# A change to a kernel

A Trainium2 kernel in raw Bass. Each change is traced through the code before it is run; then its result is given, and at the end why.

## The inputs

From the reference program:

~~~python
D_MODEL = 1024
BATCH = 1
SEQ = 256
DEPTH = 2
DEC_BATCH = 8
DEC_SEQ = 8
PAST_LEN = 2048
PAGE_SIZE = 128
HEAD_DIM = 64
ROT_DIM = HEAD_DIM // 4
ROPE_THETA = 500000.0
DIL_PAIRS = ((128, 1), (512, 4), (2048, 16))
N_GROUPS_A = 3
HEADS_PER_GROUP_A = 4
A_OUT = HEADS_PER_GROUP_A * HEAD_DIM
N_HEADS_B = 8
N_KV_B = 2
GQA_B = N_HEADS_B // N_KV_B
WINDOW_B = 128
B_Q = N_HEADS_B * HEAD_DIM
B_KV = N_KV_B * HEAD_DIM
IN_COLS = N_GROUPS_A * 3 * A_OUT + B_Q + 2 * B_KV + 2 * D_MODEL
D_FF = ((8 * D_MODEL // 3 + 127) // 128) * 128
BLK = 128
NORM_EPS = 1e-6
NEG = -1e30
SCALE = HEAD_DIM ** -0.5
kernel_name = "hybrid_dilated_sinkgqa_macaron_decode_step"
_drawn_inputs = setup_inputs
def setup_inputs(seed: int = 0) -> dict:
    key = jax.random.key(seed)
    ks = iter(jax.random.split(key, 24))
    f32 = jnp.float32
    def nrm(shape, scale):
        return jax.random.normal(next(ks), shape, f32) * scale
    def gain(shape):
        return 1.0 + 0.05 * jax.random.normal(next(ks), shape, f32)
    inp = {}
    inp["x_prompt"] = nrm((BATCH, SEQ, D_MODEL), 1.0)
    inp["x_sample"] = nrm((DEC_BATCH, DEC_SEQ, D_MODEL), 1.0)
    inp["cache_a1"] = nrm((DEPTH, DEC_BATCH, min(DIL_PAIRS[0][0], PAST_LEN), 2, HEADS_PER_GROUP_A, HEAD_DIM), 1.0)
    inp["cache_a2"] = nrm((DEPTH, DEC_BATCH, min(DIL_PAIRS[1][0], PAST_LEN), 2, HEADS_PER_GROUP_A, HEAD_DIM), 1.0)
    inp["cache_a3"] = nrm((DEPTH, DEC_BATCH, min(DIL_PAIRS[2][0], PAST_LEN), 2, HEADS_PER_GROUP_A, HEAD_DIM), 1.0)
    inp["cache_b"] = nrm((DEPTH, DEC_BATCH, min(WINDOW_B, PAST_LEN), 2, N_KV_B, HEAD_DIM), 1.0)
    inp["norm_ffn1"] = gain((DEPTH, D_MODEL))
    inp["ffn1_gate"] = nrm((DEPTH, D_MODEL, D_FF), D_MODEL ** -0.5)
    inp["ffn1_up"] = nrm((DEPTH, D_MODEL, D_FF), D_MODEL ** -0.5)
    inp["ffn1_down"] = nrm((DEPTH, D_FF, D_MODEL), D_FF ** -0.5)
    inp["norm_mix"] = gain((DEPTH, D_MODEL))
    inp["w_in"] = nrm((DEPTH, D_MODEL, IN_COLS), D_MODEL ** -0.5)
    inp["sinks"] = nrm((DEPTH, N_HEADS_B), 0.5)
    inp["w_branch_a"] = nrm((DEPTH, A_OUT, D_MODEL), A_OUT ** -0.5)
    inp["w_branch_b"] = nrm((DEPTH, B_Q, D_MODEL), B_Q ** -0.5)
    inp["w_out"] = nrm((DEPTH, D_MODEL, D_MODEL), D_MODEL ** -0.5)
    inp["norm_ffn2"] = gain((DEPTH, D_MODEL))
    inp["ffn2_gate"] = nrm((DEPTH, D_MODEL, D_FF), D_MODEL ** -0.5)
    inp["ffn2_up"] = nrm((DEPTH, D_MODEL, D_FF), D_MODEL ** -0.5)
    inp["ffn2_down"] = nrm((DEPTH, D_FF, D_MODEL), D_FF ** -0.5)
    inp["norm_final"] = gain((D_MODEL,))
    return inp
def setup_inputs(seed=0):
    import zlib
    import numpy as np
    out = dict(_drawn_inputs(seed))
    spreads = {}
    factors = {'sinks': 8.0}
    for name, (base, spread) in spreads.items():
        noise = np.random.default_rng([zlib.crc32(name.encode()), seed]).standard_normal(out[name].shape)
        drawn = base * np.exp(spread * noise) if base else spread * noise
        out[name] = __import__('jax').numpy.asarray(drawn.astype(out[name].dtype))
    for name, factor in factors.items():
        out[name] = (out[name] * factor).astype(out[name].dtype)
    return out
~~~

## The kernel

This version passes the check below. Parts that the changes do not touch are left out, as marked.

~~~python
from contextlib import ExitStack
import numpy as np
import concourse.bass as bass
from concourse import mybir
F32 = mybir.dt.float32
F32R = mybir.dt.float32r
ALU = mybir.AluOpType
ACT = mybir.ActivationFunctionType
P = 128
DEPTH = 2
D = 1024
SEQ = 256
NB, NT = 8, 8
TOK = SEQ + NB * NT
HD = 64
KD = D // P
F = ((8 * D // 3 + 127) // 128) * 128
KF = F // P
DILS = ((128, 1), (512, 4), (2048, 16))
NG = len(DILS)
SCALE = HD ** -0.5
EPS = 1e-6
NEG = -1e30
HALF = 32
CT = 13
WIN = 128
UT = 8
RAW = 4
RING = 4
DN_TILES = (6, 5, 6, 5)
DN_K0 = (0, 6, 11, 17)
BR_TILES = 6
W_OUT_AHEAD = 6
N_IN = 40
U_GU = (0, 132)
U_DN = (44, 176)
U_IN, U_BR, U_WO = 76, 116, 124
NU = 208
LOADS = (("x", 0), ("a", 0), ("x", 1), ("a", 1), ("x", 2), ("b", 0), ("x", 3), ("b", 1), ("w", 2), ("w", 3))
XPARTS = 4
LOAD_AFTER = {("b", 0): 0, ("b", 1): 1, ("w", 2): 2}
YPARTS = ((0, 3), (3, 5), (5, 7), (7, 8))
HALF_UNIT = UT // 2 * P
START_RUNS = ((0, (0, 1)), (0, (2, 3)), (1, (0, 1, 2, 3)), (0, (4, 5)), (1, (4, 5)), (0, (6, 7)), (1, (6, 7)))
WARM = 20
TILE_C = 80
R_GU, R_DN = (0, 68), (44, 112)
R_BR, R_WO = 52, 60
NR = 120
COLS = [("q", _g, _c) for _c in range(2) for _g in range(NG)]
# ... lines 51 to 55 left out
KV_UNITS = [u for u, c in enumerate(COLS) if c[0] in "kv"]
K_UNITS = [u for u in KV_UNITS if COLS[u][0] == "k"]
QK_UNITS = [u for u, c in enumerate(COLS) if c[0] in "qk"]
G_UNITS = [u for u, c in enumerate(COLS) if c[0] in ("ga", "gb")]
def qk_slot(kind, g, c):
    if g == 3:
        return 0 if kind == "k" else 1 + c
    return (5 if kind == "q" else 11) + 2 * g + c
def v_slot(g, c):
    return 6 if g == 3 else 2 * g + c
ITEMS = [("A", 0, 0), ("A", 0, 1), ("A", 1, 0), ("A", 1, 1), ("SA", 0, 0), ("SA", 1, 0)]
ITEMS += [("B", _c, _t) for _c in range(2) for _t in range(2)] + [("SB", 0, 0)]
NI = len(ITEMS)
SA0 = ITEMS.index(("SA", 0, 0))
SINKED = [i for i, _i in enumerate(ITEMS) if _i[0] in ("B", "SB")]
KV_RING = 5
KST = 3
T1 = 3
QK_GATES, QK_GATE0 = 12, 5
ROWS_LATER = 3
N_KV = 4 * CT
K_FULL = (0, CT, CT + 1)
N_QM = CT + 2
BLOCKS = (((0, 0), (0, 1), (1, 0), (2, 0)), ((1, 1), (2, 1), (0, 0), (0, 1)))
NBK = 4
def tokens(parity):
    return slice(parity, SEQ, 2)
BEATS = {10: "S0", 12: "T0 S1", 15: "T1 O0 S2", 18: "T2 O1 S3", 21: "T3 O2 S4", 24: "T4 O3 S5",
         26: "T5 O4 S6", 28: "T6 O5 S7", 30: "T7 O6 S8", 32: "T8 O7 S9", 34: "T9 O8 S10", 36: "T10 O9", 38: "O10"}
TILES = {10: 4, 12: 4, 15: 5, 18: 5, 21: 4, 23: 4, 26: 4, 28: 4, 30: 5, 32: 4, 34: 4, 36: 5}
FILL_Q = 6
# ... lines 87 to 110 left out
        for _ in range(TILES.get(u, 0)):
# ... lines 112 to 125 left out
INNER_ROWS = {}
STEPS = mixer_steps()
OUT_ORDER = [n for _k, n in STEPS if _k == "W"]
S_EVENTS = [n for _k, n in STEPS if _k == "S" and ITEMS[n][0] != "SA"]
T_EVENTS = [n for _k, n in STEPS if _k == "T"]
assert len(OUT_ORDER) == NI and len([_k for _k, _n in STEPS if _k in "KV"]) == N_KV
def before(kind, step):
    return sum(k == kind for k, _ in STEPS[:STEPS.index(step)])
def cache_load_places():
    at, last = {}, 0
    for kind, n in STEPS:
        if kind == "U":
            last = n
        if kind in ("K", "V"):
            at[n] = last
    return [8 + n for n in range(KV_RING)] + [min(at[n - KV_RING] + 7, 55) for n in range(KV_RING, N_KV)]
KV_PLACE = cache_load_places()
C_COS, C_SIN = 0, TOK
C_MA = 2 * TOK
C_MB = C_MA + NG * SEQ
C_SA = C_MB + SEQ
N_SA = NG * (P + HALF)
C_SB = C_SA + N_SA
N_SB = P + HALF
C_ID = C_SB + N_SB
N_C = C_ID + P
def constants():
# ... lines 153 to 156 left out
    pos = np.concatenate([np.arange(SEQ), np.tile(2048 + np.arange(NT), NB)]).astype(np.float32)
# ... lines 158 to 184 left out
BK_KV = 2
BK_ROWS = 6
BK_S = 3
BK_T = 5
BK_O = 7
BK_DN = 4
BK_WO = 5
BK_BR = ((3, 4), (0, 1))
def build(nc, a):
    ctx = ExitStack()
    with ctx:
        def sb(name, shape, dt=F32, where=ctx):
            return where.enter_context(nc.sbuf_tensor(name, shape, dt))
        def sem(name):
            return ctx.enter_context(nc.semaphore(name))
        const = sb("const", [P, N_C])
        ones = sb("ones", [P, P])
# ... lines 202 to 210 left out
        rms = sb("rms", [P, TOK])
        rinv = sb("rinv", [P, TOK])
        raw = sb("raw", [P, RAW, UT * P])
        whi = sb("whi", [P, RING, UT * P], F32R)
        wlo = sb("wlo", [P, RING, UT * P], F32R)
# ... lines 216 to 252 left out
            mhi = sb("mhi", [P, KD, TOK], F32R, out_mem)
            mlo = sb("mlo", [P, KD, TOK], F32R, out_mem)
            ma = sb("ma", [P, 2, TOK], F32, out_mem)
            mb = sb("mb", [P, 2, TOK], F32, out_mem)
        qm = qm_mem[:, 0:4 * N_QM * 6 * NT].rearrange("p (b j n) -> p b j n", b=4, j=N_QM)
        sh = sq[:, 0, :]
        sq0, xg = wide, wide
        pm = qm_mem[:, :].rearrange("p (f b i n) -> p f b i n", f=2, b=4, i=CT)
        ps = ctx.enter_context(nc.psum_tensor("ps", [P, 8, 512], F32))
# ... lines 262 to 269 left out
        spread = sem("spread")
# ... lines 271 to 273 left out
        whi_done = sem("whi_done")
        wlo_done = sem("wlo_done")
        unit_used = sem("unit_used")
        taken = sem("taken")
# ... lines 278 to 281 left out
        xhi_done = sem("xhi_done")
# ... lines 283 to 318 left out
        s_pts = sem("s_pts")
        s_new = sem("s_new")
        s_pv = sem("s_pv")
        s_ohi = sem("s_ohi")
        s_olo = sem("s_olo")
        mab_done = sem("mab_done")
        mhi_done = sem("mhi_done")
        mlo_done = sem("mlo_done")
        y_done = sem("y_done")
        copy_out = sem("copy_out")
        y_out = sem("y_out")
        block = ctx.enter_context(nc.Block())
        ident = const[:, C_ID:C_ID + P]
        def at(v):
            return bass.ds(v, 1)
        def plain(eng):
            eng.sem_inc(passed, 1)
        def gate(k):
            return qk[:, QK_GATE0 + k, :] if k < QK_GATES else gate_mem[:, k - QK_GATES, :]
        def segments(i):
            kind, _, t = ITEMS[i]
            return {"B": (P * (t + 1), 4), "A": (NBK * P, 2), "SB": (N_SB, 4), "SA": (N_SA, 1)}[kind]
        def segment(i, s):
            w = segments(i)[0]
            return e[:, s * w:(s + 1) * w]
        def out_place(i, o):
            kind, c, t = ITEMS[i]
            if kind == "B":
                return (o[:, 2 + 2 * c:4 + 2 * c, t * P:(t + 1) * P],
                        ps[:, BK_O, 0:2 * P].rearrange("p (c n) -> p c n", c=2))
            if kind == "A":
                return o[:, c, tokens(t)], ps[:, BK_O, 0:P]
            return (o[:, 2:6, SEQ:TOK].rearrange("p c (b n) -> p b c n", b=NB),
                    ps[:, BK_O, 0:2 * P].rearrange("p (b c n) -> p b c n", b=NB, c=4))
        def out_halves(half, hh, o):
            r = slice(HD * hh, HD * (hh + 1))
            s0 = SEQ + HALF * half
            src = ps[r, BK_O, 0:2 * (P + 2 * NT)].rearrange("p (c n) -> p c n", c=2)[:, :, 0:P]
            src = src.rearrange("p c (b x) -> p c b x", b=4)[:, :, :, NT * hh:NT * (hh + 1)]
            return o[r, 0:2, s0:s0 + HALF].rearrange("p c (b n) -> p c b n", b=4), src
        def skips_first_rows(u):
            kind, g, _ = COLS[u]
            return kind == "k" and g in (0, 3)
        def new_rows(g, c):
            return vnew[HALF * g:HALF * (g + 1), :, c * P:(c + 1) * P] if g < NG else vnb[:, :, :]
        def new_place(first, count):
            return BK_T + 1, slice(first * P, (first + count) * P)
        def score_wait(eng, L, i):
            eng.wait_ge(s_scores, L * len(S_EVENTS) + S_EVENTS.index(i) + 1)
        def transposed(i):
            return T_EVENTS.index(i) + 1
        def wait_item_out(eng, L, i):
            eng.wait_ge(s_pv, L * NI + OUT_ORDER.index(i) + 1)
        def k_stores(s):
            return len(K_UNITS[s::KST])
        def kvc_wait(eng, L, n):
            s = n % KV_RING
            per_layer = (N_KV - s + KV_RING - 1) // KV_RING
            eng.wait_ge(kvc_in[s], (L * per_layer + n // KV_RING + 1) * 16)
        def strided(ap, offset, dims):
            return bass.AP(tensor=ap.tensor, offset=ap.offset + offset, ap=[list(ap.ap[0])] + [list(d) for d in dims])
        @block.sync
        def _(sp):
# ... lines 382 to 390 left out
            def load_at(L, base, i, step, s, src, tiles):
                sp.wait_ge(wlo_done, L * NU + i * step + base + s + 1)
                sp.dma_start(raw[:, (base + s) % RAW, 0:tiles * P], src).then_inc(raw_in[(base + s) % RAW], 16)
            def one(ap):
                return ap.rearrange("o p n -> (o p) n")
            def ffn_loads(L, f):
                wg, wu, wd = (a[f"ffn{f + 1}_{k}"] for k in ("gate", "up", "down"))
                def group(i, copy):
                    for s in range(4):
                        w = (wg, wu)[s % 2]
                        load_at(L, U_GU[f], i, 4, s, one(w[at(L * KF + 2 * i + s // 2), :, :]), UT)
                        if copy is not None:
                            rows = slice(s * P // 4, (s + 1) * P // 4)
                            sp.dma_start(one(big_o[at(L), at(copy), f, rows, :].rearrange("l b k n -> (l b) k n")),
                                         one(big[at(L), at(copy), f, rows, :].rearrange("l b k n -> (l b) k n")))\
                                .then_inc(copy_out, 16)
# ... lines 407 to 494 left out
            def vpre_b(L):
                return a["vcache_b"][at(L), :, :, :].rearrange("l p b f -> (l p) b f")
            for part, n in LOADS:
# ... lines 498 to 502 left out
                else:
                    w = (a["ffn1_gate"], a["ffn1_up"])[n % 2]
                    cols = {"a": slice(0, HALF_UNIT), "b": slice(HALF_UNIT, UT * P), "w": slice(0, UT * P)}[part]
                    sp.dma_start(raw[:, n, cols], w[n // 2, :, cols]).then_inc(half_in[n] if part == "a" else raw_in[n], 16)
            for L in range(DEPTH):
                ffn_loads(L, 0)
# ... lines 509 to 511 left out
                mixer_loads(L)
                ffn_loads(L, 1)
            for part in YPARTS:
                m = slice(*part)
                sp.wait_ge(y_done, m.stop)
                sp.dma_start(a["y"][:, m, :], x[:, m, :]).then_inc(y_out, 16)
            sp.wait_ge(y_out, 16 * len(YPARTS))
            sp.wait_ge(copy_out, 16 * DEPTH * (4 * 2 * NB + 2 * KD + 4 * 2))
            sp.wait_ge(v_out, DEPTH * 7 * 48)
            for n in range(KST):
                sp.wait_ge(kst_out[n], DEPTH * k_stores(n) * 32)
        @block.tensor
        def _(pe):
            def product(out, slot, tile, hi, lo, first, last):
                w0, w1 = (w[:, slot, tile * P:(tile + 1) * P] for w in (whi, wlo))
                pe.matmul(out, w0, hi, start=first, stop=False)
                pe.matmul(out, w0, lo, start=False, stop=False)
                return pe.matmul(out, w1, hi, start=False, stop=last)
            def sum_squares(n):
                pe.wait_ge(ssq_done, (n + 1) * (KD + 1))
                pe.matmul(ps[:, BK_O, 0:TOK], ones[:, :], ssq[:, :], start=True, stop=True).then_inc(ms_ready, 1)
            def first_units(L, base, norm, bank):
                outs = []
                for s in range(2):
                    pe.wait_ge(wlo_done, L * NU + base + s + RAW + 1)
                    outs.append(bank(s))
                    for k in range(KD - 1):
# ... lines 539 to 562 left out
                def gate_up(i, units):
                    for s in units:
                        pe.wait_ge(wlo_done, L * NU + i * 4 + U_GU[f] + s + RAW + 1)
                        pe.wait_ge(taken, L * NR + i * 4 + R_GU[f] + s + 1)
                        for k in range(KD):
                            mm = product(ps[:, s, 0:TOK], s, k, xhi[:, k, :], xlo[:, k, :], k == 0, k == KD - 1)
                        mm.then_inc(unit_used, 1)
                def unit_by_halves(s):
                    for k in range(KD):
                        if k == 0:
                            pe.wait_ge(half_lo, s + 1)
                        elif k == KD // 2:
                            pe.wait_ge(wlo_done, RAW + s + 1)
                        mm = product(ps[:, s, 0:TOK], s, k, xhi[:, k, :], xlo[:, k, :], k == 0, k == KD - 1)
                    mm.then_inc(unit_used, 1)
                def first_gate_up(s):
                    pe.wait_ge(taken, L * NR + R_GU[f] + s + 1)
                    return ps[:, s, 0:TOK]
                def down(i, first):
                    for o in range(2):
                        pe.wait_ge(taken, L * NR + i * 2 + R_DN[f] + o + RING - 1)
                        for s in range(4):
                            pe.wait_ge(wlo_done, L * NU + i * 8 + U_DN[f] + 4 * o + s + RAW + 1)
                            for n in range(DN_TILES[s]):
                                k = DN_K0[s] + n
                                if first and o == 0:
                                    pe.wait_ge(actlo_done, L * 2 * KF + f * KF + 2 + k + 1)
                                mm = product(ps[:, BK_DN + o, 0:TOK], s, n, act_hi[:, k, :], act_lo[:, k, :],
                                             k == 0, k == KF - 1)
                            mm.then_inc(unit_used, 1)
# ... lines 593 to 606 left out
            def mixer_products(L):
# ... lines 608 to 729 left out
                    def q(b, j, c):
                        return qm[:, b, j, 2 * NT * c:2 * NT * c + HALF]
# ... lines 732 to 755 left out
                def cached_values(n):
                    half, i = divmod(n - 2 * CT, CT)
                    kvc_wait(pe, L, n)
                    if half == 1 and i == 0:
                        pe.wait_ge(osb_done, L * 2 + 1)
                    for b in range(4):
                        mm = pe.matmul(ps[HALF * b:HALF * (b + 1), BK_KV, 2 * P * half:2 * P * (half + 1)],
                                       pm[:, half, b, i, :],
                                       kvc[:, n % KV_RING, 2 * P * b:2 * P * (b + 1)],
                                       start=False, stop=i == CT - 1, skip_group_check=True)
                    mm.then_inc(kvc_used, 1)
                def output_rows(i):
                    pe.wait_ge(osb_done, L * 2 + ITEMS[i][1] + 1)
                    pe.wait_ge(s_olo, L * NI + OUT_ORDER.index(i))
                    for c in range(2):
                        mm = pe.transpose(ps[:, BK_O, c * P:(c + 1) * P], osb[:, c * P:(c + 1) * P], ident)
                    mm.then_inc(s_pv, 1)
# ... lines 773 to 794 left out
                for kind, n in STEPS:
                    if kind == "U" and n == 0:
                        first_units(L, U_IN, L * 3 + 1, lambda s: ps[:, s, 0:TOK])
                    elif kind == "U" and n > 1:
                        pe.wait_ge(wlo_done, L * NU + U_IN + n + RAW + 1)
                        pe.wait_ge(zs_done, L * N_IN + n - 1)
                        for k in range(KD):
# ... lines 802 to 817 left out
                for m in range(KD):
                    ba, bb = BK_BR[m % 2]
                    pe.wait_ge(wlo_done, L * NU + U_BR + m + RAW + 1)
                    if m == 0:
                        pe.wait_ge(s_olo, L * NI + NI)
                        pe.wait_ge(s_masked, L * NI + NI)
                    else:
                        if m == 1:
                            pe.wait_ge(zs_done, L * N_IN + N_IN)
                        pe.wait_ge(taken, L * NR + R_BR + m + RING - 1)
                    for k in range(BR_TILES):
                        out = ps[:, ba if k < 2 else bb, 0:TOK]
                        mm = product(out, m % RING, k, ohi[:, k, :], olo[:, k, :], k in (0, 2), k in (1, 5))
                    mm.then_inc(unit_used, 1)
                def w_out(m, ks):
                    for k in ks:
                        mm = product(ps[:, BK_WO + m % 2, 0:TOK], m % RING, k, mhi[:, k, :], mlo[:, k, :],
                                     k == 0, k == KD - 1)
                    return mm
                for m in range(KD):
                    if m != 1:
                        pe.wait_ge(wlo_done, L * NU + U_WO + m + RAW + 1)
                    if m >= 2:
                        pe.wait_ge(taken, L * NR + R_WO + m + RING - 1)
                        w_out(m, range(KD)).then_inc(unit_used, 1)
                    if m == 0:
                        for o in range(2):
                            pe.wait_ge(wlo_done, L * NU + U_WO + o + RAW + 1)
                            for k in range(W_OUT_AHEAD):
                                pe.wait_ge(mlo_done, L * KD + k + 1)
                                w_out(o, (k,))
                        for k in range(W_OUT_AHEAD, KD):
                            pe.wait_ge(mlo_done, L * KD + k + 1)
                            for o in range(2):
                                mm = w_out(o, (k,))
                                if k == KD - 1:
                                    mm.then_inc(unit_used, 1)
            pe.wait_ge(set_up, 2)
            for _ in range(WARM):
# ... lines 857 to 860 left out
                ffn_products(L, 1)
            last = 3 * DEPTH
            pe.wait_ge(ssq_done, last * (KD + 1) + KD)
            for c in range(TOK // TILE_C):
                pe.matmul(ps[0:TILE_C, BK_O, c:c + 1], ssq[:, c * TILE_C:(c + 1) * TILE_C], ones[:, 0:1],
                          start=c == 0, stop=False, skip_group_check=True)
            pe.wait_ge(sq_done, (last + 1) * KD)
            for c in range(TOK // TILE_C):
                mm = pe.matmul(ps[0:TILE_C, BK_O, c:c + 1], sq[:, (KD - 1) % 2, c * TILE_C:(c + 1) * TILE_C],
                               ones[:, 0:1], start=False, stop=c == TOK // TILE_C - 1, skip_group_check=True)
            mm.then_inc(ms_ready, 1)
            pe.wait_ge(diag_done, 1)
            pe.matmul(ps[:, BK_S, 0:TOK], ones[0:TILE_C, :], diag[0:TILE_C, :], start=True, stop=True).then_inc(spread, 1)
        @block.scalar
        def _(act):
            def round_unit(L, base, i, step, s, tiles):
                act.wait_ge(unit_used, L * NU + i * step + base + s + 1)
                act.wait_ge(raw_in[(base + s) % RAW], (L * (NU // RAW) + i * (step // RAW) + (base + s) // RAW + 1) * 16)
                nc.scalar.activation(whi[:, (base + s) % RING, 0:tiles * P], raw[:, (base + s) % RAW, 0:tiles * P],
                                     ACT.Copy).then_inc(whi_done, 1)
            def root(n):
                act.wait_ge(ms_ready, n + 1)
                nc.scalar.activation(rms[:, :], ps[:, BK_O, 0:TOK], ACT.Sqrt, bias=eps[:, :], scale=1.0 / D)\
                    .then_inc(rms_done, 1)
            def chunk(t, m):
                return t[:, m, :] if isinstance(m, int) else t[:, at(m), :].rearrange("p o n -> p (o n)")
            def gain(norm, m):
                if isinstance(norm, int) and isinstance(m, int):
                    return gains[:, norm, m:m + 1]
                g = gains[:, :, :].rearrange("p n k -> p (n k)")
                return g[:, at(norm * KD + m)]
            def round_x(norm, m, slot):
                nc.scalar.activation(chunk(xhi, m), chunk(x, m), ACT.Copy, scale=gain(norm, m)).then_inc(xhi_done, 1)
                act.wait_ge(ssq_done, norm * (KD + 1) + m)
                plain(act)
                nc.scalar.activation(sq[:, slot, :], chunk(x, m), ACT.Square).then_inc(sq_done, 1)
            def last_x(m, slot):
                norm = 3 * DEPTH
                act.wait_ge(ssq_done, norm * (KD + 1) + m)
                plain(act)
                nc.scalar.activation(sq[:, slot, :], chunk(x, m), ACT.Square).then_inc(sq_done, 1)
                nc.scalar.activation(chunk(xg, m), chunk(x, m), ACT.Copy, scale=gain(norm, m)).then_inc(xhi_done, 1)
            def ffn_act(L, f):
                def gate_up(i, first, tiles):
                    early = first and L == 0 and f == 0
                    if early:
                        round_unit(L, U_GU[f] + 4, i, 4, 0, tiles[0])
                    if first:
                        root(L * 3 + 2 * f)
                    for s in range(4):
                        if s % 2 == 0:
                            act.wait_ge(taken, L * NR + i * 4 + R_GU[f] + s + RING + 1)
                            nc.scalar.activation(gate_s[:, s // 2, :], gate_s[:, s // 2, :], ACT.Silu)\
                                .then_inc(silu_done, 1)
                        if not (early and s == 0):
                            round_unit(L, U_GU[f] + 4, i, 4, s, tiles[s])
                        if s % 2 == 1:
                            act.wait_ge(prod_done, L * 2 * KF + i * 2 + f * KF + s // 2 + 1)
                            j = i * 2 + s // 2
                            dst = act_hi[:, j, :] if isinstance(j, int) else \
                                act_hi[:, at(j), :].rearrange("p o n -> p (o n)")
                            nc.scalar.activation(dst, up_s[:, s // 2, :], ACT.Copy).then_inc(acthi_done, 1)
                def down(i, tail):
                    for o in range(2):
                        for s in range(4):
                            if not (o == 1 and tail == "end"):
                                round_unit(L, U_DN[f] + 4, i, 8, 4 * o + s,
                                           UT if o == 1 and tail == "next" else DN_TILES[s])
                        if o == 1 and tail == "end":
                            nc.scalar.activation(rms[:, 0:1], eps[:, :], ACT.Sqrt)
                        act.wait_ge(taken, L * NR + i * 2 + R_DN[f] + o + RING + 1)
                        if L == DEPTH - 1 and f == 1:
                            last_x(i * 2 + o, o)
                        else:
                            round_x(L * 3 + 1 + 2 * f, i * 2 + o, o)
# ... lines 936 to 942 left out
            def mixer_act(L):
                act.wait_ge(const_in, 32)
                for kind, n in STEPS:
# ... lines 946 to 1022 left out
                    elif kind == "E":
                        act.wait_ge(kvc_used, L * N_KV + CT)
                        nc.scalar.activation(sts[:, :], ps[:, BK_KV, 0:N_SA], ACT.Copy).then_inc(sts_done, 1)
                    elif kind == "Y":
                        act.wait_ge(kvc_used, L * N_KV + (3 + ITEMS[n][1]) * CT)
                        if ITEMS[n][1] == 1:
                            act.wait_ge(s_pv, L * NI + OUT_ORDER.index(SA0) + 1)
                        f0 = 2 * P * ITEMS[n][1]
                        nc.scalar.activation(osb[:, :], ps[:, BK_KV, f0:f0 + 2 * P], ACT.Copy).then_inc(osb_done, 1)
                    elif kind == "W":
                        act.wait_ge(s_pv, L * NI + OUT_ORDER.index(n) + 1)
# ... lines 1034 to 1037 left out
                        else:
                            to, src = out_place(n, ohi)
                            mm = nc.scalar.activation(to, src, ACT.Copy)
                        mm.then_inc(s_ohi, 1)
                for m in range(KD):
                    round_unit(L, U_BR + 4, 0, 0, m, BR_TILES if m < 4 else UT)
                    act.wait_ge(mab_done, L * KD + m + 1)
                    nc.scalar.activation(mhi[:, m, :], ma[:, m % 2, :], ACT.Copy).then_inc(mhi_done, 1)
                for m in range(KD):
                    round_unit(L, U_WO + 4, 0, 0, m, UT)
                    act.wait_ge(taken, L * NR + R_WO + m + RING + 1)
                    round_x(L * 3 + 2, m, m % 2)
            def start_half(s, b):
                cols = slice(b * HALF_UNIT, (b + 1) * HALF_UNIT)
                act.wait_ge(half_in[s] if s < 2 and b == 0 else raw_in[s], 16)
                nc.scalar.activation(whi[:, s, cols], raw[:, s, cols], ACT.Copy).then_inc(whi_done if b else half_hi, 1)
            act.dma_start(gains[:, :, :], a["gains"]).then_inc(gains_in, 16)
            act.wait_ge(set_up, 2)
            nc.scalar.activation(rms[:, 0:1], eps[:, :], ACT.Copy)
            act.wait_ge(gains_in, 16)
            for part in range(XPARTS):
                act.wait_ge(x_in[part], 16)
                for m in (2 * part, 2 * part + 1):
                    nc.scalar.activation(xhi[:, m, :], x[:, m, :], ACT.Copy, scale=gain(0, m)).then_inc(xhi_done, 1)
                start_half(part % 2, part // 2)
            start_half(2, 0)
# ... lines 1064 to 1070 left out
                ffn_act(L, 0)
                mixer_act(L)
                ffn_act(L, 1)
            act.wait_ge(ms_ready, 3 * DEPTH + 1)
            nc.scalar.activation(root_c[0:TILE_C, :], ps[0:TILE_C, BK_O, 0:TOK // TILE_C], ACT.Sqrt,
                                 bias=eps[0:TILE_C, :], scale=1.0 / D).then_inc(rms_done, 1)
        @block.vector
        def _(dve):
            def rest_unit(L, base, i, step, s, tiles):
                dve.wait_ge(whi_done, L * NU + i * step + base + s + 1)
                nc.vector.tensor_tensor(wlo[:, (base + s) % RING, 0:tiles * P], raw[:, (base + s) % RAW, 0:tiles * P],
                                        whi[:, (base + s) % RING, 0:tiles * P].bitcast(F32), ALU.subtract)\
                    .then_inc(wlo_done, 1)
            def chunk(t, m):
                return t[:, m, :] if isinstance(m, int) else t[:, at(m), :].rearrange("p o n -> p (o n)")
            def gain(norm, m):
                if isinstance(norm, int) and isinstance(m, int):
                    return gains[:, norm, m:m + 1]
                g = gains[:, :, :].rearrange("p n k -> p (n k)")
                return g[:, at(norm * KD + m)]
            def rest_x(norm, m):
                dve.wait_ge(xhi_done, norm * KD + m + 1)
                nc.vector.scalar_tensor_tensor(chunk(xlo, m), chunk(x, m), gain(norm, m), chunk(xhi, m).bitcast(F32),
                                               ALU.mult, ALU.subtract).then_inc(xs_ready, 1)
            def invert(n):
                dve.wait_ge(rms_done, n + 1)
                nc.vector.reciprocal(rinv[:, :], rms[:, :]).then_inc(rinv_ready, 1)
                dve.wait_ge(rinv_ready, n + 1)
            def add_to_x(L, bank, m, result, factor):
                nc.vector.scalar_tensor_tensor(chunk(x, m), ps[:, bank, 0:TOK], factor, chunk(x, m),
                                               ALU.mult, ALU.add).then_inc(taken, 1)
                dve.wait_ge(taken, L * NR + result + RING + 1)
            def ffn_vec(L, f):
                def gate_up(i, first, tiles):
                    early = first and L == 0 and f == 0
                    if early:
                        rest_unit(L, U_GU[f] + 4, i, 4, 0, tiles[0])
                    if first:
                        invert(L * 3 + 2 * f)
                    for s in range(4):
                        dve.wait_ge(unit_used, L * NU + i * 4 + U_GU[f] + s + RING + 1)
                        if s % 2 == 0:
                            dve.wait_ge(actlo_done, L * 2 * KF + i * 2 + f * KF + s // 2 + 1)
                        nc.vector.tensor_tensor((gate_s, up_s)[s % 2][:, s // 2, :], ps[:, s, 0:TOK], rinv[:, :],
                                                ALU.mult).then_inc(taken, 1)
                        if not (early and s == 0):
                            rest_unit(L, U_GU[f] + 4, i, 4, s, tiles[s])
                def down(i, tail):
                    norm = L * 3 + 1 + 2 * f
                    for o in range(2):
                        for s in range(4):
                            if s == 3:
                                dve.wait_ge(unit_used, L * NU + i * 8 + U_DN[f] + 4 * o + s + RING + 1)
                                add_to_x(L, BK_DN + o, i * 2 + o, i * 2 + R_DN[f] + o, 0.5)
                            if not (o == 1 and tail == "end"):
                                rest_unit(L, U_DN[f] + 4, i, 8, 4 * o + s,
                                          UT if o == 1 and tail == "next" else DN_TILES[s])
                        if norm < 3 * DEPTH:
                            rest_x(norm, i * 2 + o)
                gate_up(0, True, (UT,) * 4)
                with dve.Fori(1, KF // 2 - 1) as i:
                    gate_up(i, False, (UT,) * 4)
                gate_up(KF // 2 - 1, False, DN_TILES)
                with dve.Fori(0, KD // 2 - 1) as i:
                    down(i, "same")
                down(KD // 2 - 1, "end" if L == DEPTH - 1 and f == 1 else "next")
            def mixer_vec(L):
                dve.wait_ge(const_in, 32)
                def finish_gate(k):
                    dve.wait_ge(gtanh_done, L * 16 + k + 1)
                    nc.vector.tensor_scalar(gate(k), gate(k), 0.5, 0.5, ALU.mult, ALU.add)\
                        .then_inc(gate_ready, 1)
                shuffle = [p + 8 if p < 8 else p - 8 if p < 16 else p for p in range(32)]
                for kind, n in STEPS:
# ... lines 1145 to 1242 left out
                    elif kind == "N":
                        segs = segments(n)[1]
                        dve.wait_ge(s_exp, L * NI + n + 1)
                        if n in SINKED:
                            nc.vector.tensor_tensor(den[:, :], den[:, :], esk[:, :], ALU.add).then_inc(s_den, 1)
                            dve.wait_ge(s_den, L * len(SINKED) + SINKED.index(n) + 1)
                        nc.vector.reciprocal(rden[:, 0:segs], den[:, 0:segs]).then_inc(s_rden, 1)
                        dve.wait_ge(s_rden, L * NI + n + 1)
# ... lines 1251 to 1263 left out
                        mm.then_inc(s_olo, 1)
                for m in range(KD):
                    ba, bb = BK_BR[m % 2]
                    dve.wait_ge(unit_used, L * NU + U_BR + m + RING + 1)
                    dve.wait_ge(gate_ready, L * 16 + 2 * m + 2)
                    if m >= 2:
                        dve.wait_ge(mlo_done, L * KD + m - 1)
                    nc.vector.tensor_tensor(ma[:, m % 2, :], ps[:, ba, 0:TOK], gate(2 * m), ALU.mult)
                    nc.vector.tensor_tensor(mb[:, m % 2, :], ps[:, bb, 0:TOK], gate(2 * m + 1), ALU.mult)\
                        .then_inc(taken, 1)
                    rest_unit(L, U_BR + 4, 0, 0, m, BR_TILES if m < 4 else UT)
                for m in range(KD):
                    dve.wait_ge(unit_used, L * NU + U_WO + m + RING + 1)
                    add_to_x(L, BK_WO + m % 2, m, R_WO + m, 1.0)
                    rest_unit(L, U_WO + 4, 0, 0, m, UT)
                    rest_x(L * 3 + 2, m)
            dve.sem_inc(wlo_done, RAW)
            dve.sem_inc(unit_used, RING)
            dve.sem_inc(taken, RING)
            dve.sem_inc(actlo_done, 2)
            nc.vector.memset(ones[:, :], 1.0).then_inc(set_up, 1)
            nc.vector.memset(eps[:, :], EPS).then_inc(set_up, 1)
            def start_rest(s, b):
                cols = slice(b * HALF_UNIT, (b + 1) * HALF_UNIT)
                dve.wait_ge(whi_done if b else half_hi, s + 1)
                nc.vector.tensor_tensor(wlo[:, s, cols], raw[:, s, cols], whi[:, s, cols].bitcast(F32), ALU.subtract)\
                    .then_inc(wlo_done if b else half_lo, 1)
            dve.wait_ge(gains_in, 16)
            for part in range(XPARTS):
# ... lines 1293 to 1316 left out
            nc.vector.tensor_tensor(diag[0:TILE_C, :].rearrange("p (c n) -> p c n", c=n_c),
                                    strided(ident[0:TILE_C, 0:TILE_C], 0, ((0, n_c), (1, TILE_C))),
                                    strided(inv_c[0:TILE_C, :], 0, ((1, n_c), (0, TILE_C))), ALU.mult)\
                .then_inc(diag_done, 1)
            dve.wait_ge(spread, 1)
            dve.wait_ge(xhi_done, (3 * DEPTH + 1) * KD)
            for m0, m1 in YPARTS:
                m = slice(m0, m1)
                nc.vector.tensor_tensor(x[:, m, :], xg[:, m, :], strided(ps[:, BK_S, 0:TOK], 0, ((0, m1 - m0), (1, TOK))),
                                        ALU.mult).then_inc(y_done, m1 - m0)
        @block.gpsimd
        def _(pool):
            def chunk(t, m):
                return t[:, m, :] if isinstance(m, int) else t[:, at(m), :].rearrange("p o n -> p (o n)")
            def clear_squares(norm):
                pool.wait_ge(rinv_ready, norm)
                plain(pool)
                nc.gpsimd.memset(ssq[:, :], 0.0).then_inc(ssq_done, 1)
            def add_squares(norm, m, slot):
                pool.wait_ge(ssq_done, norm * (KD + 1) + m + 1)
                pool.wait_ge(sq_done, norm * KD + m + 1)
                nc.gpsimd.tensor_tensor(ssq[:, :], ssq[:, :], sq[:, slot, :], ALU.add).then_inc(ssq_done, 1)
            def ffn_pool(L, f):
                with pool.Fori(0, KF // 2) as i:
                    for q in range(2):
                        pool.wait_ge(silu_done, L * 2 * KF + i * 2 + f * KF + q + 1)
                        pool.wait_ge(taken, L * NR + i * 4 + R_GU[f] + 2 * q + 2 + RING)
                        nc.gpsimd.tensor_tensor(up_s[:, q, :], gate_s[:, q, :], up_s[:, q, :], ALU.mult)\
                            .then_inc(prod_done, 1)
                        pool.wait_ge(acthi_done, L * 2 * KF + i * 2 + f * KF + q + 1)
                        j = i * 2 + q
                        nc.gpsimd.tensor_tensor(chunk(act_lo, j), up_s[:, q, :], chunk(act_hi, j).bitcast(F32),
                                                ALU.subtract).then_inc(actlo_done, 1)
                norm = L * 3 + 1 + 2 * f
                clear_squares(norm)
                for i in range(KD // 2):
                    for o in range(2):
                        if not (norm == 3 * DEPTH and i == KD // 2 - 1 and o == 1):
                            add_squares(norm, i * 2 + o, o)
            def mixer_pool(L):
                pool.wait_ge(unit_used, L * NU + RING + U_IN)
                plain(pool)
                nc.gpsimd.memset(qm[:, :, :, :], 0.0).then_inc(qm_zero, 1)
                pool.wait_ge(tabs_ready, L * 2 + 2)
                for kind, n in STEPS:
                    if kind == "K" and n == 2 * CT - 1:
                        pool.wait_ge(kvc_used, L * N_KV + 2 * CT)
                        plain(pool)
                        nc.gpsimd.memset(qm_mem[:, :], 0.0).then_inc(pm_zero, 1)
                    if kind != "U":
                        continue
                    what, g, c = COLS[n]
                    pool.wait_ge(zs_done, L * N_IN + n + 1)
                    if n >= T1:
                        used_by = n - T1
                        if used_by in QK_UNITS:
                            pool.wait_ge(rope_done, L * 17 + QK_UNITS.index(used_by) + 1)
                        elif used_by in KV_UNITS:
                            pool.wait_ge(kvt_done, L * 14 + KV_UNITS.index(used_by) + 1)
                        else:
                            pool.wait_ge(gtanh_done, L * 16 + G_UNITS.index(used_by) + 1)
                    by = cosr if what in "qk" else rinv
                    nc.gpsimd.tensor_tensor(t1[:, n % T1, :], zs[:, n % 2, :], by[:, :], ALU.mult).then_inc(t1_done, 1)
                norm = L * 3 + 2
                for m in range(KD):
                    pool.wait_ge(taken, L * NR + R_BR + m + RING + 1)
                    nc.gpsimd.tensor_tensor(ma[:, m % 2, :], ma[:, m % 2, :], mb[:, m % 2, :], ALU.add)\
                        .then_inc(mab_done, 1)
                    pool.wait_ge(mhi_done, L * KD + m + 1)
                    nc.gpsimd.tensor_tensor(mlo[:, m, :], ma[:, m % 2, :], mhi[:, m, :].bitcast(F32), ALU.subtract)\
                        .then_inc(mlo_done, 1)
                clear_squares(norm)
                for m in range(KD):
                    add_squares(norm, m, m % 2)
            for L in range(DEPTH):
                ffn_pool(L, 0)
                mixer_pool(L)
                ffn_pool(L, 1)
def tiles_of(w, order=None):
    l, k, n = w.shape
    w = w.reshape(l, k // P, P, n // P, P).transpose(0, 3, 2, 1, 4).reshape(l, n // P, P, k)
    return np.ascontiguousarray(w if order is None else w[:, order]).reshape(-1, P, k)
def gqa_columns(w, axis):
    shape = list(w.shape)
    split = shape[:axis] + [2, 4, HD] + shape[axis + 1:]
    return w.reshape(split).swapaxes(axis, axis + 1).reshape(shape)
def lay_out(inputs):
# ... lines 1404 to 1409 left out
    rows = np.tile(np.repeat(s.reshape(DEPTH, 2, 4), NT, axis=2), 4)
# ... lines 1411 to 1429 left out
    tiles = [i["cache_a1"]] + [i["cache_a2"][:, :, r::4] for r in range(4)] + [i["cache_a3"][:, :, r::16] for r in range(8)]
# ... lines 1431 to 1440 left out
_OUTS = {"y": (P, KD, TOK)}
# ... lines 1442 to 1444 left out
def kernel(**inputs):
# ... lines 1446 to 1449 left out
    aps = {n: nc.dram_tensor(f"in_{n}", v.shape, mybir.dt.from_np(v.dtype), kind="ExternalInput").ap() for n, v in arrays.items()}
    for n, shape in _OUTS.items():
        aps[n] = nc.dram_tensor(f"out_{n}", shape, F32, kind="ExternalOutput").ap()
# ... lines 1453 to 1458 left out
~~~

## The check

Each version is built for the chip and then run in the instruction-level simulator with its race detector on. The run must end, and the outputs must be finite and agree with the reference within bounds. A version can fail by a data race, a semaphore race, a deadlock, NaN or inf, wrong values, a read of memory that it has not written, or a refusal by the build. The simulator fills memory that was never written with NaN and refuses most reads of bytes that still belong to an earlier tile. The race detector takes semaphore waits and drains, with what follows from them, as order. Queue order serves between TensorE's matmuls and transposes, except in the row-tile case below; on another engine it does not order a compute instruction's write after an earlier compute instruction's read, whatever the distance. It also counts as data races, when nothing orders them, two engines on one PSUM bank and 32-partition quadrant, reads included; two matmuls from different row tiles of one tiling mode into one bank and quadrant; and two Pool instructions in which different Q7 cores both read or both write the same 16 partitions, the cores being counted from each operand's start partition. A wait on an engine's compute instruction covers its earlier compute instructions. Most reads of SBUF or PSUM bytes last written under another tensor's name are refused, padding included.

## Change 1, to the kernel above

~~~diff
--- before.py
+++ after.py
@@ -39,7 +39,9 @@
 LOADS = (("x", 0), ("a", 0), ("x", 1), ("a", 1), ("x", 2), ("b", 0), ("x", 3), ("b", 1), ("w", 2), ("w", 3))
 XPARTS = 4
 LOAD_AFTER = {("b", 0): 0, ("b", 1): 1, ("w", 2): 2}
-YPARTS = ((0, 3), (3, 5), (5, 7), (7, 8))
+YPARTS = ((0, 3), (3, 5), (5, 6))
+YPOOL = (6, 7)
+WARM_END = (3, 6)
 HALF_UNIT = UT // 2 * P
 START_RUNS = ((0, (0, 1)), (0, (2, 3)), (1, (0, 1, 2, 3)), (0, (4, 5)), (1, (4, 5)), (0, (6, 7)), (1, (6, 7)))
 WARM = 20
@@ -188,7 +190,7 @@
 BK_T = 5
 BK_O = 7
 BK_DN = 4
-BK_WO = 5
+BK_WO = (5, 6, 2)
 BK_BR = ((3, 4), (0, 1))
 def build(nc, a):
     ctx = ExitStack()
@@ -322,6 +324,11 @@
         s_ohi = sem("s_ohi")
         s_olo = sem("s_olo")
         mab_done = sem("mab_done")
+        last_mab = sem("last_mab")
+        last_mlo = sem("last_mlo")
+        lo4_done = sem("lo4_done")
+        y_pool = sem("y_pool")
+        spread_sb = sem("spread_sb")
         mhi_done = sem("mhi_done")
         mlo_done = sem("mlo_done")
         y_done = sem("y_done")
@@ -515,7 +522,10 @@
                 m = slice(*part)
                 sp.wait_ge(y_done, m.stop)
                 sp.dma_start(a["y"][:, m, :], x[:, m, :]).then_inc(y_out, 16)
-            sp.wait_ge(y_out, 16 * len(YPARTS))
+            for n, m in enumerate(YPOOL):
+                sp.wait_ge(y_pool, n + 1)
+                sp.dma_start(a["y"][:, m, :], x[:, m, :]).then_inc(y_out, 16)
+            sp.wait_ge(y_out, 16 * (len(YPARTS) + len(YPOOL)))
             sp.wait_ge(copy_out, 16 * DEPTH * (4 * 2 * NB + 2 * KD + 4 * 2))
             sp.wait_ge(v_out, DEPTH * 7 * 48)
             for n in range(KST):
@@ -831,23 +841,27 @@
                     mm.then_inc(unit_used, 1)
                 def w_out(m, ks):
                     for k in ks:
-                        mm = product(ps[:, BK_WO + m % 2, 0:TOK], m % RING, k, mhi[:, k, :], mlo[:, k, :],
+                        mm = product(ps[:, BK_WO[m % 3], 0:TOK], m % RING, k, mhi[:, k, :], mlo[:, k, :],
                                      k == 0, k == KD - 1)
                     return mm
                 for m in range(KD):
                     if m != 1:
                         pe.wait_ge(wlo_done, L * NU + U_WO + m + RAW + 1)
                     if m >= 2:
-                        pe.wait_ge(taken, L * NR + R_WO + m + RING - 1)
+                        if m >= 3:
+                            pe.wait_ge(taken, L * NR + R_WO + m + RING - 2)
                         w_out(m, range(KD)).then_inc(unit_used, 1)
                     if m == 0:
                         for o in range(2):
                             pe.wait_ge(wlo_done, L * NU + U_WO + o + RAW + 1)
                             for k in range(W_OUT_AHEAD):
-                                pe.wait_ge(mlo_done, L * KD + k + 1)
+                                pe.wait_ge(mlo_done, L * (KD - 1) + k + 1)
                                 w_out(o, (k,))
                         for k in range(W_OUT_AHEAD, KD):
-                            pe.wait_ge(mlo_done, L * KD + k + 1)
+                            if k < KD - 1:
+                                pe.wait_ge(mlo_done, L * (KD - 1) + k + 1)
+                            else:
+                                pe.wait_ge(last_mlo, L + 1)
                             for o in range(2):
                                 mm = w_out(o, (k,))
                                 if k == KD - 1:
@@ -864,11 +878,15 @@
             for c in range(TOK // TILE_C):
                 pe.matmul(ps[0:TILE_C, BK_O, c:c + 1], ssq[:, c * TILE_C:(c + 1) * TILE_C], ones[:, 0:1],
                           start=c == 0, stop=False, skip_group_check=True)
+            for _ in range(WARM_END[0]):
+                pe.matmul(ps[:, 0, 0:P], ones[:, :], ones[:, :], start=True, stop=True)
             pe.wait_ge(sq_done, (last + 1) * KD)
             for c in range(TOK // TILE_C):
                 mm = pe.matmul(ps[0:TILE_C, BK_O, c:c + 1], sq[:, (KD - 1) % 2, c * TILE_C:(c + 1) * TILE_C],
                                ones[:, 0:1], start=False, stop=c == TOK // TILE_C - 1, skip_group_check=True)
             mm.then_inc(ms_ready, 1)
+            for _ in range(WARM_END[1]):
+                pe.matmul(ps[:, 0, 0:P], ones[:, :], ones[:, :], start=True, stop=True)
             pe.wait_ge(diag_done, 1)
             pe.matmul(ps[:, BK_S, 0:TOK], ones[0:TILE_C, :], diag[0:TILE_C, :], start=True, stop=True).then_inc(spread, 1)
         @block.scalar
@@ -1041,7 +1059,10 @@
                         mm.then_inc(s_ohi, 1)
                 for m in range(KD):
                     round_unit(L, U_BR + 4, 0, 0, m, BR_TILES if m < 4 else UT)
-                    act.wait_ge(mab_done, L * KD + m + 1)
+                    if m < KD - 1:
+                        act.wait_ge(mab_done, L * (KD - 1) + m + 1)
+                    else:
+                        act.wait_ge(last_mab, L + 1)
                     nc.scalar.activation(mhi[:, m, :], ma[:, m % 2, :], ACT.Copy).then_inc(mhi_done, 1)
                 for m in range(KD):
                     round_unit(L, U_WO + 4, 0, 0, m, UT)
@@ -1103,8 +1124,6 @@
             def ffn_vec(L, f):
                 def gate_up(i, first, tiles):
                     early = first and L == 0 and f == 0
-                    if early:
-                        rest_unit(L, U_GU[f] + 4, i, 4, 0, tiles[0])
                     if first:
                         invert(L * 3 + 2 * f)
                     for s in range(4):
@@ -1113,7 +1132,10 @@
                             dve.wait_ge(actlo_done, L * 2 * KF + i * 2 + f * KF + s // 2 + 1)
                         nc.vector.tensor_tensor((gate_s, up_s)[s % 2][:, s // 2, :], ps[:, s, 0:TOK], rinv[:, :],
                                                 ALU.mult).then_inc(taken, 1)
-                        if not (early and s == 0):
+                        if early and s == 0:
+                            dve.wait_ge(lo4_done, 1)
+                            dve.sem_inc(wlo_done, 1)
+                        else:
                             rest_unit(L, U_GU[f] + 4, i, 4, s, tiles[s])
                 def down(i, tail):
                     norm = L * 3 + 1 + 2 * f
@@ -1267,14 +1289,21 @@
                     dve.wait_ge(unit_used, L * NU + U_BR + m + RING + 1)
                     dve.wait_ge(gate_ready, L * 16 + 2 * m + 2)
                     if m >= 2:
-                        dve.wait_ge(mlo_done, L * KD + m - 1)
+                        dve.wait_ge(mlo_done, L * (KD - 1) + m - 1)
                     nc.vector.tensor_tensor(ma[:, m % 2, :], ps[:, ba, 0:TOK], gate(2 * m), ALU.mult)
                     nc.vector.tensor_tensor(mb[:, m % 2, :], ps[:, bb, 0:TOK], gate(2 * m + 1), ALU.mult)\
                         .then_inc(taken, 1)
+                    if m == KD - 1:
+                        dve.wait_ge(taken, L * NR + R_BR + m + RING + 1)
+                        nc.vector.tensor_tensor(ma[:, m % 2, :], ma[:, m % 2, :], mb[:, m % 2, :], ALU.add)\
+                            .then_inc(last_mab, 1)
+                        dve.wait_ge(mhi_done, (L + 1) * KD)
+                        nc.vector.tensor_tensor(mlo[:, m, :], ma[:, m % 2, :], mhi[:, m, :].bitcast(F32), ALU.subtract)\
+                            .then_inc(last_mlo, 1)
                     rest_unit(L, U_BR + 4, 0, 0, m, BR_TILES if m < 4 else UT)
                 for m in range(KD):
                     dve.wait_ge(unit_used, L * NU + U_WO + m + RING + 1)
-                    add_to_x(L, BK_WO + m % 2, m, R_WO + m, 1.0)
+                    add_to_x(L, BK_WO[m % 3], m, R_WO + m, 1.0)
                     rest_unit(L, U_WO + 4, 0, 0, m, UT)
                     rest_x(L * 3 + 2, m)
             dve.sem_inc(wlo_done, RAW)
@@ -1320,6 +1349,7 @@
                 .then_inc(diag_done, 1)
             dve.wait_ge(spread, 1)
             dve.wait_ge(xhi_done, (3 * DEPTH + 1) * KD)
+            nc.vector.tensor_copy(rms[:, :], ps[:, BK_S, 0:TOK]).then_inc(spread_sb, 1)
             for m0, m1 in YPARTS:
                 m = slice(m0, m1)
                 nc.vector.tensor_tensor(x[:, m, :], xg[:, m, :], strided(ps[:, BK_S, 0:TOK], 0, ((0, m1 - m0), (1, TOK))),
@@ -1378,7 +1408,7 @@
                     by = cosr if what in "qk" else rinv
                     nc.gpsimd.tensor_tensor(t1[:, n % T1, :], zs[:, n % 2, :], by[:, :], ALU.mult).then_inc(t1_done, 1)
                 norm = L * 3 + 2
-                for m in range(KD):
+                for m in range(KD - 1):
                     pool.wait_ge(taken, L * NR + R_BR + m + RING + 1)
                     nc.gpsimd.tensor_tensor(ma[:, m % 2, :], ma[:, m % 2, :], mb[:, m % 2, :], ALU.add)\
                         .then_inc(mab_done, 1)
@@ -1388,10 +1418,17 @@
                 clear_squares(norm)
                 for m in range(KD):
                     add_squares(norm, m, m % 2)
+            pool.wait_ge(whi_done, RAW + 1)
+            nc.gpsimd.tensor_tensor(wlo[:, 0, :], raw[:, 0, :], whi[:, 0, :].bitcast(F32), ALU.subtract)\
+                .then_inc(lo4_done, 1)
             for L in range(DEPTH):
                 ffn_pool(L, 0)
                 mixer_pool(L)
                 ffn_pool(L, 1)
+            pool.wait_ge(spread_sb, 1)
+            pool.wait_ge(xhi_done, (3 * DEPTH + 1) * KD)
+            for m in YPOOL:
+                nc.gpsimd.tensor_tensor(x[:, m, :], xg[:, m, :], rms[:, :], ALU.mult).then_inc(y_pool, 1)
 def tiles_of(w, order=None):
     l, k, n = w.shape
     w = w.reshape(l, k // P, P, n // P, P).transpose(0, 3, 2, 1, 4).reshape(l, n // P, P, k)
~~~

### Trace

1. The diff, hunk by hunk.
 - `YPARTS` loses chunks 6 and 7 to `YPOOL`; `WARM_END` is new.
 - `BK_WO` becomes `(5, 6, 2)`.
 - Five semaphores are added: `last_mab`, `last_mlo`, `lo4_done`, `y_pool`, `spread_sb`.
 - sync: two more output DMAs, with the final `y_out` count adjusted.
 - tensor: `w_out` rotates over three banks with a looser `taken` wait; `mlo_done` counts 7 a layer; warm matmuls write bank 0.
 - scalar: `mab_done` counts 7 a layer, then `last_mab`.
 - vector: the early `rest_unit` goes to Pool, with `lo4_done`; chunk 7 of `ma`/`mlo` moves to vector; the spread is copied into `rms`.
 - gpsimd: loop over 7 chunks, an early `wlo` subtract, and two final multiplies.

2. Counts of `mlo_done` and `mab_done`. Pool increments each 7 times a layer. TensorE for k=0..6 waits `L*7+k+1`: layer 1, k=6 gives 14, the total. Vector for m=2..7 waits `L*7+m-1`: 1..6 in layer 0, 8..13 in layer 1. At m=7 it needs 6, meaning chunk 5, the last user of slot 1, is done. Scalar's m=0..6 waits match. Other uses of these two semaphores may lie in left-out lines of `mixer_vec` or `mixer_act`; the printed sections hold all the branch-merge loops, so this closes on what is shown.

3. Vector's own chunk 7. `ma[:,1]` and `mb[:,1]` are written, with `mb` raising `taken`; then `dve.wait_ge(taken, L*NR + R_BR + 7 + RING + 1)`. Start value 4, plus 52+8 in layer 0, gives 64. Is that the count after the chunk-7 `mb` write? Units before `R_BR` are 52 (44 gate/up, 8 down), then 8 branches, so 64 exactly. The wait covers the earlier `ma` write too. The add raises `last_mab`; scalar waits `L+1`, writes `mhi[7]`, and raises `mhi_done` to `(L+1)*8`. Vector waits on that, which also orders its own earlier add through scalar's wait on it. Then `mlo[7]` raises `last_mlo`. Does scalar need vector between? Scalar's m=7 `round_unit` needs `unit_used` and `raw_in`, and `whi_done` precedes; vector's `rest_unit` for 7 follows. `round_unit(U_BR+4, m=7)` waits `unit_used >= base+7+1` with base 120, that is 128 raw, which after RING=4 means 124 units: unit `U_BR+7`=123 used, which was required. No cycle.

4. `ma[:,1]` reuse in the next layer: vector writes at m=1 with no `mlo_done` wait. Pool's chunk 5 was waited at m=7; vector's own chunk-7 subtract read `ma[:,1]`, and later waits such as `unit_used` on `w_out` matmuls, which wait `last_mlo`, follow. Slot 0 chunk 6 on Pool: `mlo_done` 7 is waited by TensorE at k=6 before `unit_used` of `U_WO+0`, which vector waits. Scalar's read of `ma[:,1]` is covered by `mhi_done`.

5. The memories of `mhi`, `mlo`, `ma`, `mb` sit in `out_mem`, overlaid by something else in left-out lines. Does another engine later rely on Pool having finished? Everything later passes `unit_used` of w_out, which implies `mlo_done` at the layer's total as well as `last_mlo`. The early write of `mlo[7]` by vector instead of Pool: the bytes of `mlo[7]` may have been used earlier by other tiles in the overlay; vector's own chunk-0 `ma` write already needs `unit_used` of the first branch unit, and TensorE waited `s_olo` and `s_masked` at `L*NI+NI` before it. The chain through `mhi_done` brings scalar's work. Pool's earlier uses, up to `t1`, are ordered by vector's `mlo_done` wait at m=7, which covers Pool's earlier instructions.

6. `clear_squares(norm)` on Pool for L*3+2. It waits `rinv_ready >= norm` and then clears `ssq`. Previously it followed chunk 7; now it starts after chunk 6. `ssq` was last read by TensorE's `sum_squares`, closed by `rinv_ready` through `rms_done`. Values: for norm 2, `rinv_ready` 2 means the mixer's inverse is done. Scalar's Square for norm 2 waits `ssq_done` per chunk. Writing `sq[:,slot]`: `sh = sq[:,0,:]` is an alias, used in the mixer by vector. Scalar's `round_x` comes after its `taken` wait for R_WO, far later. Closed.

7. Bank rotation. `BK_WO[m % 3]`: m=0→5, 1→6, 2→2, 3→5, 4→6, 5→2, 6→5, 7→6. For m>=3 the wait is `taken >= R_WO+m+RING-2`. At m=3, L=0: 60+3+2=65; after start 4 and 60 results, 64 plus one, so result 0 is drained. Bank 5 is free. m=7: 69, so result 4 is read from bank 6. m=2 has no `taken` wait: bank 2 is `BK_KV`. Its last readers are the "Y" copies on scalar, the `osb_done` copies. `output_rows` waits `osb_done` and `s_olo` follows; TensorE waited `s_olo` at `L*NI+NI`, which transitively covers both. TensorE's own waits on `osb_done` L*2+2 occur in `output_rows(1)` too. Bank 2 also serves the U units' `ps[:, s, ...]`? Unit 0 and 1 use banks 0,1, and others are unseen, with scalar's zs drained by `zs_done` waited at m==1, all N_IN. Left-out STEPS code could touch bank 2, but its reader chain ends in those waits.

8. After the mixer, ffn2's `first_gate_up(s)` writes `ps[:, s]` for s=0..3, so bank 2 is written at gate/up s=2. Its wait is `taken >= L*NR + R_GU[f]+s+1`, with `R_GU[1]`=68. s=0: 69, four less than 72, so results through 64 (m=4). s=2: unit path waits 71, that is 67 results: w_out m=0..6 drained. m=5 on bank 2 is the 66th result. Closed. s=0: bank 0, last used as a branch bank m=7 (`BK_BR[1]=(0,1)`), result 60, and 65 are drained. Banks 4 and 5 in the down pass: wait on `taken` at R_DN+3, all past gate/up results. Bank 6: not reused until the next layer.

9. Does the wait for m=2 lose anything else? Bank 2 has no branch use (3,4,0,1). Banks 5 and 6 as before: `BK_T`, `BK_ROWS`.

10. Early unit. Formerly vector raised `wlo_done` via `rest_unit(U_GU[0]+4, s=0)`, writing `wlo[:,0]` from `raw[:,0]` before `invert`. Now Pool waits `whi_done >= RAW+1`=5. `whi_done` increments come only from scalar: four start halves with b=1 give 4, then the early `round_unit` gives 5. That `round_unit` waits `unit_used >= 0+4+0+1`=5, after 4 initial plus unit 0. So `wlo[:,0]` is no longer read by unit 0's matmuls, and the subtract may overwrite. Pool reads `whi` and `raw`, complete. The vector start writes to `wlo[:,0]` precede unit 0 through `wlo_done`. Vector waits `lo4_done` and raises `wlo_done` by sequencer `sem_inc`: TensorE observing it follows vector's wait on `lo4_done`. Is `wlo_done` count order kept? Vector's `wlo_done` increments for units 0..3 come from engine instructions; TensorE's `unit_used` for unit 0 does not show those of units 2 and 3 finished. Could `sem_inc` overtake unit 3's subtract?

11. The sem_inc fires when the sequencer reaches it, though preceding engine instructions may be unfinished. Vector first waits `unit_used >= 0+0+0+0+RING+1`=5, `actlo_done`, issues the gate tensor_tensor, then `lo4_done`. Before it is `invert`: `rms_done` 1 ← `ms_ready`, then `dve.wait_ge(rinv_ready, 1)`. That reciprocal is a vector instruction later than all start subtracts, and the wait on it covers earlier ones. So `wlo_done` is already 4+4=8 and `sem_inc` makes 9. Distinct and ordered: the gate tensor_tensor raises `taken`, not `wlo_done`. The next `rest_unit` s=1 follows on the queue after the sequencer's own increment.

12. Deadlock around this? `sum_squares` and `first_units` partly left out; unit 4 (second group) is needed only after group 0 as `wlo_done` U_GU+4+1+RAW=9. Could TensorE need 9 before `ms_ready`? Before, vector raised it ahead of `invert`; group 1 starts after group 0's matmuls, and the matmul that raises the first `ms_ready` is in left-out `ffn_products`. Group 0's units only need up to 8, so an `ms_ready` matmul inside group 0 suffices. sync's `load_at` waits `wlo_done` also: slot 0 raw refill `wlo_done >= i*4+base+s+1`, where i=1 and base+s=0 give 5. It seems loads of raw trail by: `wlo_done` 5 for unit 4's raw (4 initial+unit 0). The load for unit 8 needs 9, thus after Pool's read. Closed for `raw`.

13. End. Scalar's `rms` last write is `rms[:,0:1]` Sqrt in the "end" down, and vector's `invert` reads earlier. Vector now writes all of `rms` with `tensor_copy`. Is vector ordered after scalar's write? Vector waits `xhi_done` final, later on scalar. Scalar's final root writes `root_c`, whose place is left out. `ps[BK_S]` read by vector after `spread`: legal; Pool reads only `rms`, `xg`, SBUF. Pool's writes to `x[6]`, `x[7]`: readers are scalar `last_x` (covered by `xhi_done`, Copy last) and vector's `add_to_x` writes, waited through `spread_sb` after vector's own `taken` wait. `xg` aliases `wide` with scalar producer. Values `YPARTS` stops 3,5,6 match `y_done`; `y_pool` 1,2; waits 16*5=80 match five DMAs.

14. Warm matmuls into bank 0 with K=128: fp32 `ones` written at set-up. Bank 0's last reader is vector's gate/up `taken`, which TensorE waited in `down`. They overlap nobody: vector reads `BK_S`, and `BK_O` is bank 7. The warm matmuls and the accumulation open in bank 7 are in different banks, so the zero region of `start=True` does not reach it, as the Trainium skill's PSUM page states one bank. The [0:TILE_C] contraction and 128-row tiles: queue order serves; same row start. The last warm six follow `ms_ready` and end before `spread`.

15. Pool against Pool: final multiplies cover the same partitions per core. Pool's early subtract likewise. Pool's last `ssq` add versus these touches other bytes. The riskiest new access is `w_out` m=2 into bank 2 without a `taken` wait, closed by `pe.wait_ge(s_olo, L * NI + NI)` after the `osb_done` copies. Second is the `sem_inc` on `wlo_done`, closed by `dve.wait_ge(rinv_ready, n + 1)`. No printed line gives a fault; the residue is the left-out lines. The forecast is a pass.

Verdict before the run: it passes the check (chance of passing: 82 in 100).

### Result

The version passed the check. It also gave the right result on a Trainium2 chip.

## Why change 1 passed

A near version failed with a data race:

~~~text
PsumBankConflict: PSUM bank conflict (core 0): DVE READ(ps) and the earlier Activation READ(ps) both use PSUM bank 3, partitions 0-31, and nothing orders them: the earlier instruction is Activation instruction #1035 and engine DVE is only synchronized with Activation instructions through #1034.
Prior Instruction I-10505 : ACT Activation wait:S[spread]>=1 out=[dt.float32@rms_set:[[320, 128], [1, 320]]] in=[dt.float32@ps_set+1536:[[4096, 128], [1, 320]], 0, 1, 0] func=ActivationFunctionType.Copy  update:S[spread_sb]++1
[cut]
~~~

From that version to this one:

~~~diff
--- before.py
+++ after.py
@@ -1096,6 +1096,4 @@
             nc.scalar.activation(root_c[0:TILE_C, :], ps[0:TILE_C, BK_O, 0:TOK // TILE_C], ACT.Sqrt,
                                  bias=eps[0:TILE_C, :], scale=1.0 / D).then_inc(rms_done, 1)
-            act.wait_ge(spread, 1)
-            nc.scalar.activation(rms[:, :], ps[:, BK_S, 0:TOK], ACT.Copy).then_inc(spread_sb, 1)
         @block.vector
         def _(dve):
@@ -1352,4 +1350,5 @@
             dve.wait_ge(spread, 1)
             dve.wait_ge(xhi_done, (3 * DEPTH + 1) * KD)
+            nc.vector.tensor_copy(rms[:, :], ps[:, BK_S, 0:TOK]).then_inc(spread_sb, 1)
             for m0, m1 in YPARTS:
                 m = slice(m0, m1)
~~~

The easiest break is the end, where the spread result in `ps[:, BK_S, 0:TOK]` (bank 3) must reach both vector's multiplies and Pool. Pool cannot read PSUM, so a copy goes to `rms`. That copy reads the same bank as the vector multiplies over `YPARTS`.

The line that keeps it right is `nc.vector.tensor_copy(rms[:, :], ps[:, BK_S, 0:TOK]).then_inc(spread_sb, 1)`. It puts every read of the spread result in that bank on vector, after `dve.wait_ge(spread, 1)`. Pool waits `spread_sb` and then touches only `xg`, `rms` and `x` in SBUF.

The near version instead had scalar wait `spread` and copy the bank with `ACT.Copy`, while vector waited the same `spread` and read it too. Both engines were released by one event. The message names the pair: Activation #1035, the `Copy` that updates `spread_sb`, and a DVE read of bank 3, partitions 0-31, with DVE synchronized only through #1034. Vector's `xhi_done` wait concerned earlier scalar work, and no wait covered the copy.

The deciding rule, in the check and in the Trainium skill's PSUM page, is that two engines on one bank and quadrant must be ordered, reads included. The skill reports that a ScalarE read with a VectorE read collides on trn2, so message and skill agree. The near version on the chip: not run.

The trace in hindsight. The forecast was right. Step 13 comes nearest: vector reads `ps[BK_S]` and "Pool reads only `rms`, `xg`, SBUF". It never states that the copy's engine matters because reads of one bank by two engines conflict, and step 15 ranks bank 2 as riskiest.

Step 8 is false at "69, four less than 72": 72 − 69 is 3; its conclusion stands, since 69 − 4 is 65 results, through index 64. It is also false at "`first_gate_up(s)` writes `ps[:, s]` for s=0..3": `first_units` calls its bank function in `for s in range(2)`. Its "all past gate/up results" is off by one at `o` = 0: R_DN + 3 less the starting 4 is R_DN − 1 results, which leaves out the last gate/up result, though every `w_out` result is covered.

Step 1 is false at "two more output DMAs": `YPARTS` falls from four parts to three and `YPOOL` adds two, so five DMAs replace four. Step 7 is false at "`output_rows(1)`": `ITEMS[1][1]` is 0, so that call would wait only for L*2+1; the wait for L*2+2 belongs to item 5, `("SA", 1, 0)`.

Steps 2, 7 and 12 rested partly on left-out lines. The pass settles for the simulator the doubts over other `mlo_done` users, unseen readers of bank 2, and the place of the first `ms_ready` matmul.

To carry over. When a change adds a copy out of a PSUM bank to feed another engine, list every engine that reads that bank and quadrant after the same semaphore: two readers of one bank and quadrant on different engines need an order between them, or the copy can sit on the engine that already reads the bank.
